# A change to a kernel

A Trainium2 kernel in Tile. Each change is traced through the code before it is run; then its result is given, and at the end why.

## The inputs

From the reference program:

~~~python
D_MODEL = 1024
BATCH = 1
SEQ = 1024
DEPTH = 2
CTX_LEN = 256
GRID_W = 64
NA_HEADS = 4
NA_HEAD_DIM = 64
NA_WIN_ROWS = 8
NA_WIN_COLS = 16
NA_QBLOCK_COLS = 16
NA_KBLOCK_COLS = 32
MLA_HEADS = 4
MLA_NOPE_DIM = 64
MLA_ROPE_DIM = 32
MLA_V_DIM = 64
MLA_Q_RANK = 256
MLA_KV_RANK = 128
MLA_QBLOCK = 128
CM_GROUPS = 4
CM_GROUP_DIM = 64
CM_CHUNK = 128
SC_WIDTH = 256
SC_TAPS = 3
NA_WIDTH = NA_HEADS * NA_HEAD_DIM
MLA_WIDTH = MLA_HEADS * MLA_V_DIM
CM_WIDTH = CM_GROUPS * CM_GROUP_DIM
D_MIX = NA_WIDTH + MLA_WIDTH + CM_WIDTH + SC_WIDTH
IN_SIZES = (NA_WIDTH, NA_WIDTH, NA_WIDTH, NA_WIDTH,
            MLA_Q_RANK, MLA_KV_RANK, MLA_ROPE_DIM, MLA_WIDTH,
            CM_WIDTH, CM_WIDTH, CM_WIDTH,
            SC_WIDTH, SC_WIDTH, SC_WIDTH, SC_WIDTH)
D_IN = sum(IN_SIZES)
IN_SPLIT_POINTS = tuple(int(s) for s in np.cumsum(IN_SIZES)[:-1])
ROPE_BASE = 10000.0
NORM_EPS = 1e-6
NEG_INF = -1e9
kernel_name = "hybrid_headgroup_diffusion_block"
def setup_inputs(seed: int = 0) -> dict:
    key = jax.random.key(seed)
    ks = jax.random.split(key, 24)
    f32 = jnp.float32
    def nrm(k, shape, scale):
        return jax.random.normal(k, shape, f32) * scale
    return {
        "x": nrm(ks[0], (BATCH, SEQ, D_MODEL), 1.0),
        "c": nrm(ks[1], (BATCH, D_MODEL), 1.0),
        "ctx": nrm(ks[2], (BATCH, CTX_LEN, D_MODEL), 1.0),
        "c_ctx": nrm(ks[3], (D_MODEL,), 1.0),
        "norm_g": 1.0 + nrm(ks[4], (DEPTH, D_MODEL), 0.02),
        "w_mod": nrm(ks[5], (DEPTH, D_MODEL, 3 * D_MODEL), 0.5 * D_MODEL ** -0.5),
        "b_mod": nrm(ks[6], (DEPTH, 3 * D_MODEL), 0.01),
        "w_in": nrm(ks[7], (DEPTH, D_MODEL, D_IN), D_MODEL ** -0.5),
        "na_rpb": nrm(ks[8], (DEPTH, NA_HEADS, 2 * NA_WIN_ROWS - 1, 2 * NA_WIN_COLS - 1), 0.1),
        "mla_qn_g": 1.0 + nrm(ks[9], (DEPTH, MLA_Q_RANK), 0.02),
        "mla_w_uq": nrm(ks[10], (DEPTH, MLA_Q_RANK, MLA_HEADS * (MLA_NOPE_DIM + MLA_ROPE_DIM)), MLA_Q_RANK ** -0.5),
        "mla_kvn_g": 1.0 + nrm(ks[11], (DEPTH, MLA_KV_RANK), 0.02),
        "mla_w_ukv": nrm(ks[12], (DEPTH, MLA_KV_RANK, MLA_HEADS * (MLA_NOPE_DIM + MLA_V_DIM)), MLA_KV_RANK ** -0.5),
        "cm_ln_g": 1.0 + nrm(ks[13], (DEPTH, CM_WIDTH), 0.02),
        "cm_w_s": nrm(ks[14], (DEPTH, CM_GROUPS, CM_CHUNK, CM_CHUNK), CM_CHUNK ** -0.5),
        "cm_b_s": 1.0 + nrm(ks[15], (DEPTH, CM_GROUPS, CM_CHUNK), 0.02),
        "sc_w": nrm(ks[16], (DEPTH, SC_TAPS, SC_WIDTH), SC_TAPS ** -0.5),
        "w_out": nrm(ks[17], (DEPTH, D_MIX, D_MODEL), D_MIX ** -0.5),
        "final_g": 1.0 + nrm(ks[18], (D_MODEL,), 0.02),
    }
def setup_inputs(seed=0):
    import zlib
    import numpy as np
    out = dict(_drawn_inputs(seed))
    spreads = {}
    factors = {'ctx': 4.721,
     'norm_g': 6.786,
     'b_mod': 5.656,
     'na_rpb': 64.0,
     'mla_qn_g': 45.49,
     'mla_w_uq': 4.696,
     'mla_kvn_g': 49.529,
     'cm_ln_g': 64.0,
     'cm_b_s': 64.0,
     'final_g': 8.28}
    for name, (base, spread) in spreads.items():
        noise = np.random.default_rng([zlib.crc32(name.encode()), seed]).standard_normal(out[name].shape)
        drawn = base * np.exp(spread * noise) if base else spread * noise
        out[name] = jnp.asarray(drawn.astype(out[name].dtype))
    for name, factor in factors.items():
        out[name] = (out[name] * factor).astype(out[name].dtype)
    return out
~~~

## The kernel

This version passes the check below. Parts that the changes do not touch are left out, as marked.

~~~python
from contextlib import ExitStack
import numpy as np
import concourse.bass as bass
import concourse.tile as tile
from concourse import mybir
from concourse.masks import make_identity
from concourse._compat import with_exitstack
F32 = mybir.dt.float32
F32R = mybir.dt.float32r
AF = mybir.ActivationFunctionType
ALU = mybir.AluOpType
AX = mybir.AxisListType
PSUM = bass.MemoryType.PSUM
DRAM = bass.MemoryType.DRAM
D = 1024
SEQ = 1024
CTX = 256
TOK = SEQ + CTX
DEPTH = 2
# ... lines 20 to 27 left out
KC = D // 128
CHUNKS = ((0, 512), (512, 512), (1024, 256))
# ... lines 30 to 36 left out
BLOCKS = ("cu0", "cu1", "cg0", "cg1", "dc0", "dh0", "db0", "dg0", "dc1", "dh1", "db1", "dg1",
          "ckv0", "cq0", "cq1", "ak0", "ak1", "aq0", "aq1", "bg0", "bg1", "ag0", "ag1")
KCS = (0, 8, 24, 32)
CLS = (0, 1, 1, 2)
V_NG, V_BM, V_QN, V_KV, V_LN, V_SC, V_FG = 0, 8, 32, 34, 35, 37, 43
NV = 51
def _rope_tables():
    nf = 8
    t = np.arange(SEQ)
# ... lines 46 to 51 left out
    c = np.stack([cos, cos], axis=2).reshape(SEQ, 32)
    s = np.stack([-sin, sin], axis=2).reshape(SEQ, 32)
# ... lines 54 to 56 left out
def _bias_index():
    out = np.empty((2, 3, 128, 384), np.int64)
    for half in range(2):
        for cls, cb in enumerate((0, 1, 3)):
            q = np.arange(128)
            r = 8 * half + q // 16
            qc = cb * 16 + q % 16
            i = np.arange(384) // 32
            j = np.arange(384) % 32
            kr = 4 * half + i
            kc = KCS[cb] + j
            rs = np.clip(r - 4, 0, 8)
            cs = np.clip(qc - 8, 0, 48)
            ok = ((kr[None] >= rs[:, None]) & (kr[None] < rs[:, None] + 8)
                  & (kc[None] >= cs[:, None]) & (kc[None] < cs[:, None] + 16))
            ri = kr[None] - r[:, None] + 7
            ci = np.clip(kc[None] - qc[:, None], -15, 15) + 15
            out[half, cls] = np.where(ok, ri * 31 + ci, 15 * 31)
    return out
@with_exitstack
def backbone(ctx: ExitStack, tc: tile.TileContext, a, yT, dbg=None):
    nc = tc.nc
    act, dve, pool, sp = nc.scalar, nc.vector, nc.gpsimd, nc.sync
    dbg = dbg or {}
    const = ctx.enter_context(tc.tile_pool(name="const", bufs=1))
    sb = ctx.enter_context(tc.tile_pool(name="sb", bufs=1))
# ... lines 83 to 96 stand in the diff
        elif len(shape) == 3:
            v = v.rearrange("p (a b c) -> p a b c", a=shape[0], b=shape[1])
        return v
    def PS(tag, shape):
        uid[0] += 1
        n = int(np.prod(shape))
        t = ps.tile([128, 512], F32, tag=tag, name=f"ps{tag}{uid[0]}", bufs={"b": 5, "t": 2, "v": 1}[tag])
        v = t[:, :n]
        if len(shape) == 2:
            v = v.rearrange("p (a b) -> p a b", a=shape[0])
        elif len(shape) == 3:
            v = v.rearrange("p (a b c) -> p a b c", a=shape[0], b=shape[1])
        return v
    def C(name, shape, dt=F32, bufs=1):
        uid[0] += 1
        return const.tile([128] + list(shape), dt, tag=name, name=f"{name}_{uid[0]}", bufs=bufs)
    def after(inst, prev):
        if prev is not None:
# ... lines 115 to 118 left out
    class Pe:
        chained, last = False, None
        def _next(self, m):
            if self.chained:
                after(m, self.last)
                self.last = m
            return m
        def matmul(self, *p, **k):
            return self._next(nc.tensor.matmul(*p, **k))
        def transpose(self, *p, **k):
            return self._next(nc.tensor.transpose(*p, **k))
        def chain(self, on):
            self.chained, self.last = on, None
    pe = Pe()
    def f(ap):
        return ap.bitcast(F32)
    def mm3(out, ops, prev=None):
        n = 3 * len(ops)
        i = 0
        last = None
        for lh, ll, rh, rl in ops:
            for l_, r_ in ((lh, rh), (lh, rl), (ll, rh)):
                m = pe.matmul(out, l_, r_, start=(i == 0), stop=(i == n - 1))
                if i == 0:
                    after(m, prev)
                last = m
                i += 1
        return last
    ident = C("ident", [128])
# ... lines 148 to 187 left out
    def sumsq_add(acc, kc, xa, tag="tmp"):
# ... lines 189 to 191 left out
        else:
            sq = T(tag, [512])
            act.activation(sq[:, :n], xa, AF.Square)
            dve.tensor_tensor(acc[:, :n], acc[:, :n], sq[:, :n], ALU.add)
    def stats_finish(acc, n, more=None):
        nt = n // 128
# ... lines 198 to 226 left out
    def mod_group(l, gi):
# ... lines 228 to 235 left out
        pc = PS("t", [2, 2])
# ... lines 237 to 246 left out
    def mod_group_dve(l, gi):
# ... lines 248 to 256 left out
        pc = T("s", [2, 2, 1])
        dve.tensor_tensor(pc[:, :, :nc_], part[:, :, :nc_, 0:1], part[:, :, :nc_, 1:2], ALU.add)
        mod_store(l, gi, pc[:, :, :, 0], nc_)
    def mod_store(l, gi, pc, nc_=2):
# ... lines 261 to 269 left out
    def split(hi, lo, raw, hi_eng="act", lo_eng="pool"):
        if hi_eng == "act":
            act.copy(hi, raw)
        elif hi_eng == "pool":
            pool.tensor_scalar(hi, raw, 1.0, None, ALU.mult)
        else:
            dve.tensor_copy(hi, raw)
        (pool if lo_eng == "pool" else dve).tensor_tensor(lo, raw, f(hi), ALU.subtract)
    def w_load(src):
        raw = T("wr", [1024])
        sp.dma_start(raw, src)
        return raw
    def w_block(src, scale=None, raw=None, **k):
        if raw is None:
            raw = w_load(src)
        hi, lo = T("wh", [1024], F32R), T("wl", [1024], F32R)
        if scale is None:
            split(hi, lo, raw, **k)
        else:
            act.activation(hi, raw, AF.Copy, scale=scale)
            dve.scalar_tensor_tensor(lo, raw, scale, f(hi), ALU.mult, ALU.subtract)
        return hi.rearrange("p (k n) -> p k n", k=8), lo.rearrange("p (k n) -> p k n", k=8)
    def w_tok(src, ncol, tags=("wh", "wl")):
        out = []
        for hf in range(2):
            th, tl = tags if hf else ("st", "st")
            hi, lo = T(th, [4, ncol], F32R), T(tl, [4, ncol], F32R)
            for q in range(2):
                raw = T("wr", [2, ncol])
                sp.dma_start(raw, src[hf][:, q * 2 * ncol:(q + 1) * 2 * ncol].rearrange("p (k n) -> p k n", k=2))
                split(hi[:, 2 * q:2 * q + 2, :], lo[:, 2 * q:2 * q + 2, :], raw)
            out.append((hi, lo))
        return lambda kc, hl: out[kc // 4][hl][:, kc % 4, :]
# ... lines 303 to 306 left out
        for kc in range(KC):
            h_one(m, c, kc, cond, n, bc, H)
    def h_one(m, c, kc, cond, n, bc, H):
        if c < 2:
            H[c, kc] = T("g", [2, 512], F32R)
            hi, lo = H[c, kc][:, 0, :], H[c, kc][:, 1, :]
        else:
# ... lines 314 to 316 left out
            hi, lo = t[:, kc % 2, 0, :], t[:, kc % 2, 1, :]
        xa = xap(kc, c)
        tmp = T("tmp", [512])[:, :n]
        dve.scalar_tensor_tensor(tmp, xa, m["A"][:, kc, cond:cond + 1], bc, ALU.mult, ALU.mult)
        act.activation(hi, tmp, AF.Identity, bias=m["B"][:, kc, cond:cond + 1])
# ... lines 322 to 324 left out
    def layer(l, H):
        last = l == DEPTH - 1
        v = vecs[l]
        def hap(c, kc, hl):
            if c < 2:
                return H[c, kc][:, hl, :]
            return H[c, kc - kc % 2][:, kc % 2, hl, :]
# ... lines 332 to 338 left out
        scr = {k: dr.tile(s, F32, name=f"scr_{k}{l}", tag=f"scr_{k}{l}") for k, s in
# ... lines 340 to 342 left out
        def map_(fc, c):
            if c < 2:
                if (fc, c) not in M:
                    M[fc, c] = T("x", [512])
                return M[fc, c]
            if (fc // 2, 2) not in M:
                M[fc // 2, 2] = T("x", [2, 256])
            return M[fc // 2, 2][:, fc % 2, :]
        all_chunks = (0, 1, 2) if not last else (0, 1)
        def proj(name, chunks, evac, scale=None):
            b_ = BLOCKS.index(name)
            hi, lo = w_block(a["wtb"][l, b_], scale, first_raw.get((l, b_)))
            for c in chunks:
                p = PS("b", [CHUNKS[c][1]])
                mm3(p, [(hi[:, kc, :], lo[:, kc, :], hap(c, kc, 0), hap(c, kc, 1)) for kc in range(KC)])
                evac(c, p)
            if fillers:
                fillers.pop(0)()
        def gate(c, p, fc):
            n = CHUNKS[c][1]
            sg = T("tmp", [512])[:, :n]
            act.activation(sg, p, AF.Silu)
            m = map_(fc, c)
            pool.tensor_tensor(m, m, sg, ALU.mult)
# ... lines 367 to 370 left out
        def cu(c):
            for j, (hi, lo) in enumerate(cuw):
                p = PS("b", [CHUNKS[c][1]])
                mm3(p, [(hi[:, kc, :], lo[:, kc, :], hap(c, kc, 0), hap(c, kc, 1)) for kc in range(KC)])
                act.activation(map_(4 + j, c), p, AF.Gelu)
        vns = {}
        def cv_tokens(c):
            nt = CHUNKS[c][1] // 128
            vns[c] = T("g", [nt, 4, 64])
            for i in range(nt):
                t = c * 4 + i
                p = PS("b", [256])
                mm3(p, [(htok(t, kc, 0), htok(t, kc, 1), wcv(kc, 0), wcv(kc, 1)) for kc in range(KC)])
                gv = T("v1", [4, 64])
# ... lines 385 to 392 left out
                dve.tensor_scalar(ve, mv[:, :, 1], EPS, None, ALU.add)
                r = rstd_of(ve, 4)
                for g in range(4):
                    dve.tensor_scalar(vns[c][:, i, g, :], gv[:, g, :], mv[:, g, 0:1], r[:, g:g + 1],
                                      ALU.subtract, ALU.mult)
        def cv_gate(c):
            nt = CHUNKS[c][1] // 128
            for j in range(2):
                sgp = PS("b", [nt, 128])
                for i in range(nt):
                    for g in (2 * j, 2 * j + 1):
                        pe.matmul(sgp[(g % 2) * 64:(g % 2) * 64 + 64, i, :], vns[c][:, i, g, :], wsT[:, g, :],
                                  start=True, stop=True)
                t2 = T("tmp", [nt, 128])
                dve.scalar_tensor_tensor(t2, sgp, v[:, V_LN + j:V_LN + j + 1],
                                         bs[:, j, :].unsqueeze(1).to_broadcast([128, nt, 128]), ALU.mult, ALU.add)
                m = map_(4 + j, c).rearrange("p (t n) -> p t n", n=128)
                pool.tensor_tensor(m, m, t2, ALU.mult)
        if l == 0:
            for c in all_chunks:
                cu(c)
            for _ in range(2):
                fillers.pop(0)()
        wcv = early.get(l) or w_tok(a["wcv"][l], 256)
        for c in all_chunks:
            if l > 0:
                cu(c)
# ... lines 420 to 470 stand in the diff
            sq = T("tmp", [512])[:, :n]
            act.activation(sq, p, AF.Square)
            raw = T("tmp", [512])[:, :n]
            act.activation(raw, p, AF.Copy, scale=v[:, V_KV:V_KV + 1])
            pss = PS("t", [nt, 2])
            for i in range(nt):
                pe.matmul(pss[:, i, :], sq[:, i * 128:(i + 1) * 128], ones, start=True, stop=True)
            ve = T("s", [nt])
            dve.tensor_scalar(ve, pss[:, :, 0], 1.0 / 128, EPS, ALU.mult, ALU.add)
            pb = bcast_rows(rstd_of(ve, nt), nt)
            dve.tensor_tensor(raw, raw, pb, ALU.mult)
            st = T("st", [2, 512], F32R)[:, :, :n]
# ... lines 483 to 505 stand in the diff
            for c in all_chunks:
                nt = CHUNKS[c][1] // 128
                pss = PS("t", [nt, 2])
                for i in range(nt):
                    pe.matmul(pss[:, i, :], cqsq[c][:, i * 128:(i + 1) * 128], ones, start=True, stop=True)
                dve.tensor_scalar(ve[:, c * 4:c * 4 + nt], pss[:, :, 0], 1.0 / 256, EPS, ALU.mult, ALU.add)
            r = rstd_of(ve, nq)
            sm = float(np.float32(96) ** np.float32(-0.5))
            dve.tensor_scalar(rq[:, 0, :nq], r, sm, None, ALU.mult)
            dve.tensor_scalar(rq[:, 1, :nq], r, -sm, None, ALU.mult)
        def k_evac(c, p, j):
            o, n = CHUNKS[c]
            st = T("st", [2, 512], F32R)[:, :, :n]
# ... lines 519 to 526 stand in the diff
                s0 = st[:, 0, :].rearrange("p (b r n) -> p b r n", b=4, r=8)
                s1 = st[:, 1, :].rearrange("p (b r n) -> p b r n", b=4, r=8)
            else:
                pv_, s0, s1 = p, st[:, 0, :], st[:, 1, :]
# ... lines 531 to 572 stand in the diff
            sp.dma_start(raw, a["wuq"][l])
            hi, lo = T("wr", [2, 512], F32R), T("wr", [2, 512], F32R)
            for k in range(2):
                s_ = v[:, V_QN + k:V_QN + k + 1]
                act.activation(hi[:, k, :], raw[:, k * 512:(k + 1) * 512], AF.Copy, scale=s_)
                dve.scalar_tensor_tensor(lo[:, k, :], raw[:, k * 512:(k + 1) * 512], s_, f(hi[:, k, :]),
                                         ALU.mult, ALU.subtract)
            up["q"] = hi, lo
            raw = T("st", [512])
            sp.dma_start(raw, a["wukv"][l])
            t = T("g", [2, 512], F32R)
            split(t[:, 0, :], t[:, 1, :], raw)
            up["k"] = t[:, 0, :], t[:, 1, :]
            for c in (2, 0, 1):
                o, n = CHUNKS[c]
                ck[c] = T("g", [2, n], F32R)
                pool.dma_start(ck[c], scr["ck"][:, :, o:o + n].rearrange("h p n -> p h n"))
            for c in (0, 1) if last else (2, 0, 1):
                o, n = CHUNKS[c]
                if c == 2:
                    t = T("g", [2, 2, n], F32R)
                for j in range(2):
                    cq[c, j] = t[:, j] if c == 2 else T("g", [2, n], F32R)
                    pool.dma_start(cq[c, j], scr["cq"][:, j * 128:(j + 1) * 128, o:o + n].rearrange("h p n -> p h n"))
        ev = [0]
        def evac(dst, src):
            ev[0] += 1
            if ev[0] % 2 == 0:
                dve.tensor_copy(dst, src)
            else:
                act.copy(dst, src)
        def row_sums(rs, nq_):
            ssum = T("s", [nq_, 2, 1])
            dve.tensor_reduce(ssum, rs, AX.X, ALU.add)
            rc = T("s", [nq_, 2, 1])
            dve.reciprocal(rc, ssum)
            rb = T("tmp", [nq_, 2, 64])
            dve.tensor_copy(rb, rc.to_broadcast([128, nq_, 2, 64]))
            return rb
        def normalise(rb, nq_, m_view, pv, shape3=None):
            pb = PS("t", [nq_ * 128])
            for q in range(nq_):
                pe.transpose(pb[:, q * 128:(q + 1) * 128], rb[:, q].rearrange("p h n -> p (h n)"), ident)
            g = T("tmp", [nq_ * 128])
            gv = g if shape3 is None else g.rearrange(shape3[0], **shape3[1])
            pbv = pb if shape3 is None else pb.rearrange(shape3[0], **shape3[1])
# ... lines 619 to 622 left out
        def mla_keys(pair):
# ... lines 624 to 626 left out
            for c in (2, 0, 1):
                o, n = CHUNKS[c]
                p = PS("b", [n])
                s_ = slice(pair * 128, pair * 128 + 128)
# ... lines 631 to 639 left out
        def mla_values():
            ukh, ukl = up["k"]
            for c in range(3):
                nt = CHUNKS[c][1] // 128
                vt = T("g", [nt, 256])
                for i in range(0, nt, 2):
                    p = PS("b", [2, 256])
                    prev = None
                    for k in range(2):
                        s_ = slice((i + k) * 128, (i + k + 1) * 128)
# ... lines 650 to 652 left out
        class Mla:
            def __init__(self, pair, q0, cidx, keys):
                self.pair, self.q0, self.cidx, self.keys = pair, q0, cidx, keys
                self.o = q0 - CHUNKS[cidx][0]
                self.ks = [8, 9] + (list(range(8)) if len(keys) > 1 else [])
                self.P, self.pts = {}, {}
            def prep(self):
# ... lines 660 to 665 left out
                for h in range(2):
                    s_ = slice((2 * pair + h) * 128, (2 * pair + h + 1) * 128)
# ... lines 668 to 678 left out
            def scores(self, h, t):
# ... lines 680 to 682 left out
                st = {}
                def product(i):
                    c = keys[i]
                    K, Q = Ks[self.pair], self.Q
                    if i == 0:
                        st["mx"], st["sps"] = T("s", [len(keys)]), []
                    s_ = PS("b", [CHUNKS[c][1]])
                    mm3(s_, [(Q[:, 0, h, qs], Q[:, 1, h, qs], K[h, c][:, 0, :], K[h, c][:, 1, :])])
                    dve.reduce_max(st["mx"][:, i:i + 1], s_, AX.X)
                    st["sps"].append(s_)
                    if i + 1 == len(keys):
                        softmax()
                def softmax():
# ... lines 696 to 703 left out
                    pc = T("pc", [256])
# ... lines 705 to 712 left out
            def transpose(self, n):
                kk = self.ks[n]
                pt_ = PS("t", [2, 256])
                for h in range(2):
                    for t in range(2):
                        pe.transpose(pt_[:, h, t * 128:(t + 1) * 128], self.P[h, t, kk], ident)
                self.pts[n] = T("pt", [2, 256])
                evac(self.pts[n], pt_)
            def values(self, n):
# ... lines 722 to 724 left out
                for h in range(2):
                    hh = 2 * self.pair + h
# ... lines 727 to 756 left out
        class Na:
            groups = {}
            def __init__(self, half, pair, cb):
                self.half, self.pair, self.cb = half, pair, cb
                self.PT = {}
            def group(self):
                k = (self.half, self.pair)
                if k not in self.groups:
                    qd = []
                    for h in range(2):
                        hh = 2 * self.pair + h
# ... lines 768 to 775 left out
            def prep(self):
                if self.cb == 2:
                    self.bt = na_units[na_units.index(self) - 1].bt
                    return
                self.bt = T("st", [2, 384])
                sp.dma_start(self.bt, a["nab"][l, 2 * self.pair:2 * self.pair + 2, self.half, CLS[self.cb]]
                             .rearrange("h p n -> p h n"))
            def scores(self):
                half, pair, cb = self.half, self.pair, self.cb
                qs = slice(cb * 128, cb * 128 + 128)
                st = {}
# ... lines 787 to 800 left out
                def context():
                    g = self.group()
                    qd, rs, mx, pl, pc = g["qd"], g["rs"], st["mx"], self.pl, self.pc
                    s_ = PS("b", [2, 256])
# ... lines 805 to 820 left out
            def transpose(self, n):
                js = self.jobs[n]
                pt_ = PS("t", [len(js), 128])
                for k, (i, h) in enumerate(js):
                    src = (self.pl[:, h, i * 128:i * 128 + 128] if i < 3
                           else self.pc[h][:, (i - 3) * 128:(i - 2) * 128])
                    pe.transpose(pt_[:, k, :], src, ident)
                self.PT[n] = T("pt", [len(js), 128])
                evac(self.PT[n], pt_)
            def values(self, n):
# ... lines 831 to 834 left out
                for k, (i, h) in enumerate(self.jobs[n]):
                    hh = 2 * self.pair + h
# ... lines 837 to 860 left out
        class Both:
            def __init__(self, small, large):
                self.small, self.large = small, large
            def prep(self):
                self.small.prep()
                self.large.prep()
# ... lines 867 to 877 left out
        class NaCtx:
            def __init__(self, pair):
                self.pair = pair
                self.P = {}
            def prep(self):
                self.qd = T("st", [2, 2, 256], F32R)
                for hl in range(2):
                    for dup in range(2):
                        pool.dma_start(self.qd[dup * 64:dup * 64 + 64, hl],
                                       scr["q"][hl, self.pair * 128:self.pair * 128 + 128, 1024:1280]
                                       .rearrange("(h p) n -> p h n", p=64))
                self.rs = T("s", [2, 2, 1])
            def scores(self, t):
                s_ = PS("b", [2, 256])
# ... lines 892 to 901 left out
                pc = [T("pc", [256]) for _ in range(2)]
# ... lines 903 to 908 left out
            def steps(self):
                pts = {}
                def transpose(kk):
                    pt_ = PS("t", [2, 256])
                    for h in range(2):
                        for t in range(2):
                            pe.transpose(pt_[:, h, t * 128:(t + 1) * 128], self.P[t][h][:, kk * 128:(kk + 1) * 128],
                                         ident)
                    pts[kk] = T("pt", [2, 256])
                    evac(pts[kk], pt_)
                def first():
                    transpose(0)
                    transpose(1)
                def second():
                    pv = PS("v", [256])
                    for kk in range(2):
                        for h in range(2):
                            hh = 2 * self.pair + h
# ... lines 927 to 948 left out
        def out_block(fb, chunks, w=None, **k):
            hi, lo = w or w_block(a["wout"][l, fb], **k)
            rows = slice(fb * 128, fb * 128 + 128)
            for key in chunks:
# ... lines 953 to 971 left out
                if not last and c < 2:
                    sp.dma_start(x1[rows, o:o + n], xa)
                if key == (1, 256, 256) and fb == 7:
                    more[key] = T("tmp", [512])
# ... lines 976 to 978 left out
                if last:
                    act.activation(xa, xa, AF.Copy, scale=v[:, V_FG + fb:V_FG + fb + 1])
        def finish(key):
            c, s0, n = key
            bc = stats_finish(accs[key], n, more.get(key))
            if not last:
                make_h(l + 1, c, bc, Hn)
                return
            o = CHUNKS[c][0] + s0
            if n == 256:
                for i in range(4):
                    xa = xs[i, key]
                    (pool if i == 0 else dve).tensor_tensor(xa, xa, bc.unsqueeze(1).to_broadcast([128, 2, n]), ALU.mult)
                    (sp, act)[i % 2].dma_start(yT[i * 256:i * 256 + 256, o:o + n].rearrange("(k p) n -> p k n", p=128), xa)
                return
            for fb in range(8):
                xa = x[fb, c]
                (pool if fb % 3 == 2 else dve).tensor_tensor(xa, xa, bc, ALU.mult)
                sp.dma_start(yT[fb * 128:fb * 128 + 128, o:o + n], xa)
        na_units = [Na(half, pair, cb) for half in range(2) for pair in range(2) for cb in range(4)]
        units = []
        for pair in range(2):
            for qb in range(4):
                un = Mla(pair, qb * 256, qb // 2, (0, 1, 2))
                units.append(Both(Mla(pair, 1024, 2, (2,)), un) if qb == 0 and not last else un)
        n0 = len(units)
        units += na_units if last else [Both(NaCtx(i), un) if i < 2 else un for i, un in enumerate(na_units)]
        k0 = (0, 0, 512)
        fetch = {"kc": na_ctx_keys, "vc": na_ctx_values}
        for i in range(4):
            fetch[f"k{i}"] = lambda i=i: na_keys(i)
            fetch[f"v{i}"] = lambda i=i: na_values(i)
            fetch[f"q{i}"] = na_units[4 * i].group
        before = {}
        for at, names in LOADS:
            before.setdefault(n0 + at, []).extend(fetch[n] for n in names.split())
        behind = {na_units[5]: [lambda: merged(0, FCS[:4])], na_units[6]: [lambda: merged(0, FCS[4:6])],
                  na_units[7]: [lambda: merged(0, FCS[6:7])], na_units[8]: [lambda: merged(0, FCS[7:])]}
        for fb in range(8):
            behind.setdefault(na_units[8 + fb], []).append(lambda fb=fb: out_block(fb, [k0], hi_eng="pool"))
# ... lines 1019 to 1030 stand in the diff
            if u + 1 < len(units):
                ps_.insert(len(ps_) // 2 if u + 1 < n0 else 0, units[u + 1].prep)
            queue += ps_
            ends.append(len(queue))
        ahead = [min(e + LEAD + 1, ends[-1]) if u + 1 < n0 else ends[min(u + 1, len(units) - 1)]
                 for u, e in enumerate(ends)] + [ends[-1]]
        at = 0
        def scores_to(n):
            nonlocal at
            while at < n:
# ... lines 1041 to 1043 left out
        mla_values()
        mla_keys(1)
        pe.chain(True)
        for u, un in enumerate(units):
            for fn in before.get(u, []):
                fn()
            scores_to(ahead[u])
            steps = un.steps()
            for k, step in enumerate(steps):
# ... lines 1053 to 1058 stand in the diff
            ks2 = [(1, 0, 512), (2, 0, 256)]
            for fb in range(8):
                out_block(fb, ks2, lo_eng="dve")
                if fb == 0:
                    finish(k0)
                if fb == EARLY:
                    early[l + 1] = w_tok(a["wcv"][l + 1], 256, ("g", "g"))
            for k in ks2:
                finish(k)
        else:
            ws = {fb: (T("g", [1024], F32R), T("g", [1024], F32R)) for fb in range(8)}
            raws = [T(("wr", "wh", "wl")[fb % 3], [1024]) for fb in range(8)]
            for fb in range(8):
                sp.dma_start(raws[fb], a["wout"][l, fb])
            for i in range(2):
                k = (1, 256 * i, 256)
                for fb in range(8):
                    if i == 0:
                        split(*ws[fb], raws[fb], lo_eng="dve" if fb % 2 == 0 else "pool")
                    out_block(fb, [k], [t.rearrange("p (k n) -> p k n", k=8) for t in ws[fb]])
                    if fb == 0:
                        finish(k0 if i == 0 else (1, 0, 256))
            finish((1, 256, 256))
        return Hn
    layer_vecs(0)
    bcs = []
    def x_stats(c):
        n = CHUNKS[c][1]
        acc = T("pt", [512])
        for kc in range(KC):
            sumsq_add(acc, kc, xap(kc, c), "pt")
# ... lines 1090 to 1095 stand in the diff
            load_x(i)
        elif kind == "m":
            mod_load(0, i)
        elif kind == "w":
            raws[0, i] = w_load(a["wtb"][0, i])
        elif kind == "s":
            x_stats(i)
        elif kind == "g":
            mod_group(0, i)
# ... lines 1105 to 1110 stand in the diff
    tabc = C("tabc", [1])
    sp.dma_start(tabc, a["tabc"])
    cond_rows()
    x1 = dr.tile([D, SEQ], F32, name="x1", tag="x1")
    layer_vecs(1)
    todo_mod = [(0, gi) for gi in range(8, 12)] + [(1, gi) for gi in range(12)]
    def mod_filler(i):
        if i > 0:
            mod_group_dve(*todo_mod[i - 1])
# ... lines 1120 to 1122 left out
    for l in range(DEPTH):
        H = layer(l, H)
def _layout(i):
# ... lines 1126 to 1133 left out
    for l in range(DEPTH):
# ... lines 1135 to 1139 left out
        for j in range(2):
            vec[l, :, V_SC + 3 * j:V_SC + 3 * j + 3] = i["sc_w"][l][:, j * 128:(j + 1) * 128].T
# ... lines 1142 to 1198 left out
~~~

## The check

Each version is built for the chip and then run in the instruction-level simulator with its race detector on. The run must end, and the outputs must be finite and agree with the reference within bounds. A version can fail by a data race, a semaphore race, a deadlock, NaN or inf, wrong values, a read of memory that it has not written, or a refusal by the build. The simulator fills memory that was never written with NaN and refuses most reads of bytes that still belong to an earlier tile. Tile gives a tile its slot at its first write; tiles of one tag take their slots in the order in which the code first writes them, while other ready work may be reordered; a deadlock over slots is found when the kernel is built.

## Change 1, to the kernel above

~~~diff
--- before.py
+++ after.py
@@ -83,14 +83,24 @@
     ps = ctx.enter_context(tc.tile_pool(name="ps", bufs=1, space=PSUM))
     dr = ctx.enter_context(tc.tile_pool(name="dr", bufs=1, space=DRAM))
     uid = [0]
-    BUFS = {"x": 20, "g": 24, "wr": 2, "wh": 2, "wl": 2, "st": 2, "tmp": 6, "pt": 6, "v1": 3, "pc": 8, "s": 12}
+    home = {}
+    class Phase:
+        def __init__(self, name, tags):
+            self.cm, self.tags = tc.tile_pool(name=name, bufs=1, reuse_waits="tile"), tags
+            p = self.cm.__enter__()
+            home.update({t: p for t in tags})
+        def close(self):
+            for t in self.tags:
+                del home[t]
+            self.cm.__exit__(None, None, None)
+    BUFS = {"x": 20, "g": 24, "wr": 2, "wh": 2, "wl": 2, "st": 2, "tmp": 6, "pt": 6, "v1": 3, "pc": 8, "s": 12, "o": 4}
     SIZE = {"x": 512, "g": 1024, "wr": 1024, "wh": 1152, "wl": 1152, "st": 1152, "tmp": 512, "pt": 512,
-            "v1": 256, "pc": 256, "s": 40}
+            "v1": 256, "pc": 256, "s": 40, "o": 1024}
     def T(tag, shape, dt=F32):
         uid[0] += 1
         n = int(np.prod(shape))
         assert n <= SIZE[tag], (tag, shape)
-        t = sb.tile([128, SIZE[tag]], dt, tag=tag, name=f"{tag}{uid[0]}", bufs=BUFS[tag])
+        t = home.get(tag, sb).tile([128, SIZE[tag]], dt, tag=tag, name=f"{tag}{uid[0]}", bufs=BUFS[tag])
         v = t[:, :n]
         if len(shape) == 2:
             v = v.rearrange("p (a b) -> p a b", a=shape[0])
@@ -420,51 +430,22 @@
             cv_tokens(c)
             if c > 0:
                 cv_gate(c - 1)
-        cv_tail = [lambda: cv_gate(all_chunks[-1])]
-        for j in range(2):
-            proj(f"cg{j}", all_chunks, lambda c, p: gate(c, p, 4 + j))
-            while cv_tail:
-                cv_tail.pop()()
-        for j in range(2):
-            fc = 6 + j
-            w = [v[:, V_SC + 3 * j + i:V_SC + 3 * j + i + 1] for i in range(3)]
-            proj(f"dc{j}", all_chunks, lambda c, p: act.copy(map_(fc, c), p))
-            zl = T("g", [1024])
-            zc = None if last else T("tmp", [256])
-            def conv_in(c, p):
-                z = zl[:, c * 512:(c + 1) * 512] if c < 2 else zc
-                dve.tensor_tensor(z, p, map_(fc, c), ALU.mult)
-            proj(f"dh{j}", all_chunks, conv_in)
-            for c in all_chunks:
-                n = CHUNKS[c][1]
-                o, z, zn = (c * 512, zl, 1024) if c < 2 else (0, zc, 256)
-                m = map_(fc, c)
-                pool.tensor_scalar(m, z[:, o:o + n], w[1], None, ALU.mult)
-                s = 1 if o == 0 else 0
-                dve.scalar_tensor_tensor(m[:, s:], z[:, o + s - 1:o + n - 1], w[0], m[:, s:], ALU.mult, ALU.add)
-                e = n - 1 if o + n == zn else n
-                dve.scalar_tensor_tensor(m[:, :e], z[:, o + 1:o + 1 + e], w[2], m[:, :e], ALU.mult, ALU.add)
-            def mulb(c, p):
-                m = map_(fc, c)
-                dve.tensor_tensor(m, p, m, ALU.mult)
-            proj(f"db{j}", all_chunks, mulb)
-            proj(f"dg{j}", all_chunks, lambda c, p: gate(c, p, fc))
         def spill(dst, src):
             sp.dma_start(dst, src)
-        wav = w_tok(a["wav"][l], 288)
         KR = T("tmp", [10, 32])
         tabt = T("tmp", [2, 8, 32])
         sp.dma_start(tabt, a["tabt"])
-        for t in range(10):
+        def av_tile(t, wav):
             p = PS("b", [288])
             mm3(p, [(htok(t, kc, 0), htok(t, kc, 1), wav(kc, 0), wav(kc, 1)) for kc in range(KC)])
             sv = T("v1", [256])
             act.copy(sv, p[:, :256])
             spill(scr["v"][t * 128:(t + 1) * 128, :], sv)
             dve.tensor_copy(KR[:, t, :], p[:, 256:288])
-        for cb in range(4):
-            spill(scr["vw"][cb].rearrange("(r c) n -> r c n", c=32),
-                  scr["v"][:SEQ, :].rearrange("(r c) n -> r c n", c=64)[:, KCS[cb]:KCS[cb] + 32, :])
+        def av_windows():
+            for cb in range(4):
+                spill(scr["vw"][cb].rearrange("(r c) n -> r c n", c=32),
+                      scr["v"][:SEQ, :].rearrange("(r c) n -> r c n", c=64)[:, KCS[cb]:KCS[cb] + 32, :])
         def ckv_evac(c, p):
             o, n = CHUNKS[c]
             nt = n // 128
@@ -483,23 +464,20 @@
             act.copy(st[:, 0, :], raw)
             dve.tensor_tensor(st[:, 1, :], raw, f(st[:, 0, :]), ALU.subtract)
             spill(scr["ck"][:, :, o:o + n].rearrange("h p n -> p h n"), f(st))
-        proj("ckv0", (0, 1, 2), ckv_evac)
         rq = C("rq", [2, 10], bufs=2)
         def cq_evac(c, p, j):
             o, n = CHUNKS[c]
-            sq = T("tmp" if j else "x", [512])[:, :n]
-            if j == 0:
-                cqsq[c] = sq
+            second = c in cqsq
+            sq = T("tmp" if second else "x", [512])[:, :n]
+            cqsq.setdefault(c, sq)
             act.activation(sq, p, AF.Square)
             st = T("st", [2, 512], F32R)[:, :, :n]
             act.copy(st[:, 0, :], p)
             dve.tensor_tensor(st[:, 1, :], p, f(st[:, 0, :]), ALU.subtract)
             spill(scr["cq"][:, j * 128:(j + 1) * 128, o:o + n].rearrange("h p n -> p h n"), f(st))
-            if j:
+            if second:
                 pool.tensor_tensor(cqsq[c], cqsq[c], sq, ALU.add)
         cqsq = {}
-        for j in range(2):
-            proj(f"cq{j}", all_chunks, lambda c, p: cq_evac(c, p, j))
         def cq_stats():
             nq = 8 if last else 10
             ve = T("s", [10])[:, :nq]
@@ -519,8 +497,11 @@
             act.copy(st[:, 0, :], p)
             dve.tensor_tensor(st[:, 1, :], p, f(st[:, 0, :]), ALU.subtract)
             spill(scr["k"][:, j * 128:(j + 1) * 128, o:o + n].rearrange("h p n -> p h n"), f(st))
-        def q_evac(c, p, j):
+        def q_evac(c, p, j, scale=1.0):
             o, n = CHUNKS[c]
+            if scale != 1.0:
+                p, raw = T("tmp", [512]), p
+                act.activation(p, raw, AF.Copy, scale=scale)
             st = T("st", [2, 512], F32R)[:, :, :n]
             if c < 2:
                 pv_ = p.rearrange("p (r b n) -> p b r n", r=8, b=4)
@@ -531,42 +512,206 @@
             act.copy(s0, pv_)
             dve.tensor_tensor(s1, pv_, f(s0), ALU.subtract)
             spill(scr["q"][:, j * 128:(j + 1) * 128, o:o + n].rearrange("h p n -> p h n"), f(st))
-        KRd = T("g", [8, 128])
-        KRc = T("tmp", [2, 128])
-        krt = T("tmp", [2, 8, 32])
-        k5 = KR[:, 0:8, :].rearrange("p t (a h n) -> p (t a) h n", a=2, h=2)
-        s5 = tabt[:, 1, :, :].rearrange("p t (a h n) -> p (t a) h n", a=2, h=2)
-        d5 = krt[:, 1, :, :].rearrange("p t (a h n) -> p (t a) h n", a=2, h=2)
-        pool.tensor_tensor(krt[:, 0, :, :], KR[:, 0:8, :], tabt[:, 0, :, :], ALU.mult)
-        for hh in range(2):
-            pool.tensor_tensor(d5[:, :, hh, :], k5[:, :, 1 - hh, :], s5[:, :, hh, :], ALU.mult)
-        for i in range(4):
-            pool.tensor_tensor(KRd[:, :, i * 32:(i + 1) * 32], krt[:, 0, :, :], krt[:, 1, :, :], ALU.add)
-            pool.tensor_copy(KRc[:, :, i * 32:(i + 1) * 32], KR[:, 8:10, :])
-        for j in range(2):
-            proj(f"ak{j}", (0, 1, 2), lambda c, p: k_evac(c, p, j))
-            if j == 0:
-                cq_stats()
-        for c in range(3):
-            o, n = CHUNKS[c]
-            nt = n // 128
-            pk = PS("t", [nt, 128])
-            for i in range(nt):
-                pe.transpose(pk[:, i, :], KRd[:, c * 4 + i, :] if c < 2 else KRc[:, i, :], ident)
-            st = T("st", [2, 512], F32R)[:, :, :n]
-            act.copy(st[64:128, 0, :], pk[64:128])
-            dve.tensor_tensor(st[64:128, 1, :], pk[64:128], f(st[64:128, 0, :]), ALU.subtract)
-            spill(scr["kr"][:, :, o:o + n].rearrange("h p n -> p h n"), f(st[64:128]))
-        for j in range(2):
-            proj(f"aq{j}", all_chunks, lambda c, p: q_evac(c, p, j), scale=0.125)
-        for j in range(2):
-            proj(f"bg{j}", all_chunks, lambda c, p: act.activation(map_(2 + j, c), p, AF.Silu))
-        agw = [w_block(a["wtb"][l, BLOCKS.index(f"ag{j}")]) for j in range(2)]
+        def kr_rotate():
+            KRd = [T("x", [4, 128]) for _ in range(2)]
+            KRc = T("tmp", [2, 128])
+            krt = T("tmp", [2, 8, 32])
+            k5 = KR[:, 0:8, :].rearrange("p t (a h n) -> p (t a) h n", a=2, h=2)
+            s5 = tabt[:, 1, :, :].rearrange("p t (a h n) -> p (t a) h n", a=2, h=2)
+            d5 = krt[:, 1, :, :].rearrange("p t (a h n) -> p (t a) h n", a=2, h=2)
+            pool.tensor_tensor(krt[:, 0, :, :], KR[:, 0:8, :], tabt[:, 0, :, :], ALU.mult)
+            for hh in range(2):
+                pool.tensor_tensor(d5[:, :, hh, :], k5[:, :, 1 - hh, :], s5[:, :, hh, :], ALU.mult)
+            for i in range(4):
+                for c in range(2):
+                    pool.tensor_tensor(KRd[c][:, :, i * 32:(i + 1) * 32], krt[:, 0, 4 * c:4 * c + 4, :],
+                                       krt[:, 1, 4 * c:4 * c + 4, :], ALU.add)
+                pool.tensor_copy(KRc[:, :, i * 32:(i + 1) * 32], KR[:, 8:10, :])
+            return KRd, KRc
+        def kr_transpose(KRd, KRc):
+            for c in range(3):
+                o, n = CHUNKS[c]
+                nt = n // 128
+                pk = PS("t", [nt, 128])
+                for i in range(nt):
+                    pe.transpose(pk[:, i, :], KRd[c][:, i, :] if c < 2 else KRc[:, i, :], ident)
+                st = T("st", [2, 512], F32R)[:, :, :n]
+                act.copy(st[64:128, 0, :], pk[64:128])
+                dve.tensor_tensor(st[64:128, 1, :], pk[64:128], f(st[64:128, 0, :]), ALU.subtract)
+                spill(scr["kr"][:, :, o:o + n].rearrange("h p n -> p h n"), f(st[64:128]))
+        nop = [0]
+        def w_op(raw):
+            t = T(("wh", "wl")[nop[0] % 2], [2, 512], F32R)
+            nop[0] += 1
+            split(t[:, 0, :], t[:, 1, :], raw)
+            return t.rearrange("p h (k n) -> p h k n", k=4)
+        R = {}
+        def right_sums(i):
+            t = {}
+            for k, (c, kc) in enumerate(((0, i), (1, i), (1, i + 4), (0, i + 4))):
+                t[k] = T("x", [512])
+                (pool if k == 3 else dve).tensor_tensor(t[k], f(H[c, kc][:, 0, :]), f(H[c, kc][:, 1, :]), ALU.add)
+            R["11", i], R["21", i], R["22", i] = H[0, i], H[0, i + 4], H[1, i + 4]
+            for name, o, p_, q_ in (("1", 0, 1, 0), ("3", 1, 2, 1), ("2", 2, 2, 0), ("4", 3, 3, 2)):
+                dve.tensor_tensor(t[o], t[p_], t[q_], ALU.subtract)
+                r = R[name, i] = T("o" if i < 2 and name in "23" else "g", [2, 512], F32R)
+                split(r[:, 0, :], r[:, 1, :], t[o], lo_eng="dve" if name in "12" else "pool")
+        def product(p, w, name, first=True):
+            n = 0
+            for i in range(4):
+                r = R[name, i]
+                for wl_, rl_ in ((0, 0), (0, 1), (1, 0)):
+                    pe.matmul(p, w[:, wl_, i, :], r[:, rl_, :], start=first and n == 0, stop=n == 11,
+                              skip_group_check=True)
+                    n += 1
+        def proj2(base, evac, mid=None):
+            r = {}
+            for j in range(2):
+                for k in range(2):
+                    r[j, k] = T("x", [512])
+                    sp.dma_start(r[j, k], a["wtb"][l, BLOCKS.index(f"{base}{j}")][:, k * 512:(k + 1) * 512])
+            q = T("wr", [2, 512])
+            a11, a12 = w_op(r[0, 0]), w_op(r[0, 1])
+            dve.tensor_tensor(q[:, 1, :], r[0, 0], r[1, 0], ALU.subtract)
+            dve.tensor_tensor(r[1, 0], r[1, 0], r[1, 1], ALU.add)
+            dve.tensor_tensor(q[:, 0, :], r[1, 0], r[0, 0], ALU.subtract)
+            dve.tensor_tensor(r[0, 1], r[0, 1], q[:, 0, :], ALU.subtract)
+            s2, s1 = w_op(q[:, 0, :]), w_op(r[1, 0])
+            x_, y_ = PS("b", [512]), PS("b", [512])
+            product(x_, a11, "11")
+            m1 = T("tmp", [512])
+            act.copy(m1, x_)
+            product(y_, a12, "21")
+            dve.tensor_tensor(m1, y_, m1, ALU.add)
+            evac(0, m1, 0)
+            s3 = w_op(q[:, 1, :])
+            product(x_, s2, "2", False)
+            u2 = T("tmp", [512])
+            act.copy(u2, x_)
+            s4 = w_op(r[0, 1])
+            z_ = PS("b", [512])
+            product(z_, s1, "1")
+            z5 = T("tmp", [512])
+            dve.tensor_copy(z5, z_)
+            if mid is not None:
+                mid()
+            a22 = w_op(r[1, 1])
+            product(x_, s3, "3", False)
+            dve.tensor_tensor(z5, x_, z5, ALU.add)
+            evac(1, z5, 1)
+            product(z_, s4, "22", False)
+            dve.tensor_tensor(u2, z_, u2, ALU.add)
+            evac(1, u2, 0)
+            product(x_, a22, "4", False)
+            evac(0, x_, 1)
+        def block_c(name, c, evac):
+            hi, lo = w_block(a["wtb"][l, BLOCKS.index(name)])
+            p = PS("b", [CHUNKS[c][1]])
+            mm3(p, [(hi[:, kc, :], lo[:, kc, :], hap(c, kc, 0), hap(c, kc, 1)) for kc in range(KC)])
+            evac(c, p)
+        def standard():
+            cv_tail = [lambda: cv_gate(all_chunks[-1])]
+            for j in range(2):
+                proj(f"cg{j}", all_chunks, lambda c, p: gate(c, p, 4 + j))
+                while cv_tail:
+                    cv_tail.pop()()
+            for j in range(2):
+                fc = 6 + j
+                w = [v[:, V_SC + 3 * j + i:V_SC + 3 * j + i + 1] for i in range(3)]
+                proj(f"dc{j}", all_chunks, lambda c, p: act.copy(map_(fc, c), p))
+                zl = T("g", [1024])
+                zc = None if last else T("tmp", [256])
+                def conv_in(c, p):
+                    z = zl[:, c * 512:(c + 1) * 512] if c < 2 else zc
+                    dve.tensor_tensor(z, p, map_(fc, c), ALU.mult)
+                proj(f"dh{j}", all_chunks, conv_in)
+                for c in all_chunks:
+                    n = CHUNKS[c][1]
+                    o, z, zn = (c * 512, zl, 1024) if c < 2 else (0, zc, 256)
+                    m = map_(fc, c)
+                    pool.tensor_scalar(m, z[:, o:o + n], w[1], None, ALU.mult)
+                    s = 1 if o == 0 else 0
+                    dve.scalar_tensor_tensor(m[:, s:], z[:, o + s - 1:o + n - 1], w[0], m[:, s:], ALU.mult, ALU.add)
+                    e = n - 1 if o + n == zn else n
+                    dve.scalar_tensor_tensor(m[:, :e], z[:, o + 1:o + 1 + e], w[2], m[:, :e], ALU.mult, ALU.add)
+                def mulb(c, p):
+                    m = map_(fc, c)
+                    dve.tensor_tensor(m, p, m, ALU.mult)
+                proj(f"db{j}", all_chunks, mulb)
+                proj(f"dg{j}", all_chunks, lambda c, p: gate(c, p, fc))
+            wav = w_tok(a["wav"][l], 288)
+            for t in range(10):
+                av_tile(t, wav)
+            av_windows()
+            proj("ckv0", (0, 1, 2), ckv_evac)
+            for j in range(2):
+                proj(f"cq{j}", all_chunks, lambda c, p: cq_evac(c, p, j))
+            kr = kr_rotate()
+            for j in range(2):
+                proj(f"ak{j}", (0, 1, 2), lambda c, p: k_evac(c, p, j))
+                if j == 0:
+                    cq_stats()
+            kr_transpose(*kr)
+            for j in range(2):
+                proj(f"aq{j}", all_chunks, lambda c, p: q_evac(c, p, j), scale=0.125)
+            for j in range(2):
+                proj(f"bg{j}", all_chunks, lambda c, p: act.activation(map_(2 + j, c), p, AF.Silu))
+        def paired():
+            right_sums(0)
+            right_sums(1)
+            cv_gate(1)
+            proj("ckv0", (2, 1, 0), ckv_evac)
+            for j in range(2):
+                block_c(f"ak{j}", 2, lambda c, p: k_evac(c, p, j))
+            wav = w_tok(a["wav"][l], 288)
+            for t in (8, 9, 4, 5, 6, 7):
+                av_tile(t, wav)
+            right_sums(2)
+            right_sums(3)
+            for t in range(4):
+                av_tile(t, wav)
+            av_windows()
+            kr = kr_rotate()
+            proj2("cg", lambda c, p, j: gate(c, p, 4 + j))
+            kr_transpose(*kr)
+            proj2("dc", lambda c, p, j: act.copy(map_(6 + j, c), p))
+            z = {}
+            def conv_in(c, p, j):
+                z[j, c] = T("x", [512])
+                dve.tensor_tensor(z[j, c], p, map_(6 + j, c), ALU.mult)
+            proj2("dh", conv_in)
+            for j in range(2):
+                w = [v[:, V_SC + 3 * j + i:V_SC + 3 * j + i + 1] for i in range(3)]
+                for c in range(2):
+                    m = map_(6 + j, c)
+                    pool.tensor_scalar(m, z[j, c], w[1], None, ALU.mult)
+                    for d, s_, k in ((m[:, 1:], z[j, c][:, :511], 0), (m[:, :511], z[j, c][:, 1:], 2),
+                                     (m[:, 0:1], z[j, 0][:, 511:], 0) if c else (m[:, 511:], z[j, 1][:, 0:1], 2)):
+                        dve.scalar_tensor_tensor(d, s_, w[k], d, ALU.mult, ALU.add)
+            def mulb(c, p, j):
+                m = map_(6 + j, c)
+                dve.tensor_tensor(m, p, m, ALU.mult)
+            proj2("db", mulb)
+            proj2("dg", lambda c, p, j: gate(c, p, 6 + j))
+            proj2("cq", cq_evac)
+            proj2("ak", k_evac)
+            cq_stats()
+            proj2("aq", lambda c, p, j: q_evac(c, p, j, 0.125))
+            proj2("bg", lambda c, p, j: act.activation(map_(2 + j, c), p, AF.Silu))
+        agw = []
+        def ag_weights():
+            agw.extend(w_block(a["wtb"][l, BLOCKS.index(f"ag{j}")]) for j in range(2))
         def ag(c):
             for j, (hi, lo) in enumerate(agw):
                 p = PS("b", [CHUNKS[c][1]])
                 mm3(p, [(hi[:, kc, :], lo[:, kc, :], hap(c, kc, 0), hap(c, kc, 1)) for kc in range(KC)])
                 act.activation(map_(j, c), p, AF.Silu)
+        if last:
+            ph = Phase("prj", ("o",))
+            paired()
+        else:
+            standard()
+            ag_weights()
         ck, cq, up = {}, {}, {}
         def mla_load():
             raw = T("st", [1024])
@@ -1019,12 +1164,16 @@
         order = (0, 1) if last else (2, 0, 1)
         if last:
             mla_load()
-        for c in order[:-1]:
-            ag(c)
-            if c == 2:
-                mla_load()
-        units[0].prep()
-        ag(order[-1])
+            proj2("ag", lambda c, p, j: act.activation(map_(j, c), p, AF.Silu), units[0].prep)
+            ph.close()
+        else:
+            for c in order[:-1]:
+                ag(c)
+                if c == 2:
+                    mla_load()
+            units[0].prep()
+            ag(order[-1])
+        ph = Phase("att", ("pt", "pc"))
         queue, ends = [], []
         for u, un in enumerate(units):
             ps_ = un.pieces()
@@ -1053,6 +1202,7 @@
                 step()
                 scores_to(ahead[u] + (ahead[u + 1] - ahead[u]) * (k + 1) // len(steps))
         pe.chain(False)
+        ph.close()
         merged(1)
         if not last:
             merged(2, range(8))
@@ -1090,6 +1240,7 @@
         bcs.append(stats_finish(acc, n))
     H = {}
     raws = {}
+    ph = Phase("begin", ("pt",))
     for op in STARTUP:
         kind, i = op[0], int(op[1])
         if kind == "x":
@@ -1105,6 +1256,7 @@
         else:
             for c in map(int, op[2:]):
                 h_one(mod[0], c, i, 0 if c < 2 else 1, CHUNKS[c][1], bcs[c], H)
+    ph.close()
     first_raw = raws
     tab = C("tab", [1024])
     sp.dma_start(tab, a["tab"])
~~~

### Trace

1. Hunks in diff order.
   - Allocator: `Phase` pools; new tag "o" (4 slots of 4 KiB). "pt" and "pc" move out of `sb` into the phases "begin" and "att"; "o" lives in "prj".
   - Projections: the old inline code moves into `standard()`. `av_tile` and `av_windows` become functions.
   - `cq_evac`: "second" is now decided by `c in cqsq`. `q_evac` gains a scaled copy in "tmp".
   - New: `kr_rotate`/`kr_transpose` (KRd in two "x" tiles), `w_op` (wh/wl alternating), `right_sums` (x, o, g), `product` (PSUM accumulation with `start=False`), `proj2` (4 "x", 1 "wr", 3 "tmp", 3 "b" banks), `paired()` for l = 1, `ag_weights`.
   - Before attention: for `last`, `mla_load()` and then `proj2("ag", ...)` with `units[0].prep` as `mid`. Phase "att" opens after it and closes after the chain ends. Phase "begin" surrounds startup.

2. Space. "pt" is 6 x 2 KiB = 12 KiB and "pc" is 8 x 1 KiB = 8 KiB, 20 KiB in all, formerly permanent. The phases follow one another and need 12, 16 and 20 KiB. Nothing grows.

3. Is the seven-product algebra right? With b11 = (0,i), b12 = (1,i), b22 = (1,i+4), b21 = (0,i+4), the loop gives "1" = b12-b11, "3" = b22-b12, "2" = b22-"1", "4" = b21-"2". The left side gives S1 = a21+a22, S2 = S1-a11, S3 = a11-a21, S4 = a12-S2.
   - Chunk 0, j 0: a11·b11 + a12·b21.
   - x_ after S2: U2 = P1+P6. z5 = U2+P7+P5 is chunk 1, j 1.
   - u2 = U2+P5+P3 is chunk 1, j 0.
   - x_ + a22·"4" is chunk 0, j 1.
   
   All four are the Winograd identities. `r[0, 1]` is overwritten after `w_op(r[0, 1])` has read it as a12, a write-after-read that Tile orders.

4. Does `start=False` after a read add correctly? `product(x_, a11, "11")` begins with start and covers all 512 columns on 128 partitions of its own bank. The Trainium skill's page on PSUM says that engine reads leave the has_written bits alone and that a matmul without the first flag adds where the bit is set. The sum continues in x_, and likewise in z_.

5. `cq_evac` is called in the order (0,0), (1,1), (1,0), (0,1) as (chunk, j). Each chunk's first call stores an "x" tile; the second makes a "tmp" tile and adds. Both halves are summed before `cq_stats()`.

6. Convolution seams: for c = 0 the third term adds z[j,1][:, 0:1] into column 511 with w[2]; for c = 1 it adds z[j,0] column 511 into column 0 with w[0]. This matches the old 1024-wide window.

7. "g", 24 slots, layer 1. H for chunks 0 and 1 holds 16. The context H tiles (`hap` pairs two kc, so 4 tiles; their allocation is left out) would make 20. With vns[1] that is 21 at `right_sums(0)`. The first two calls put only "1" and "4" in "g", 4 tiles; the last waits for vns[1], which `cv_gate(1)` releases without needing a "g" slot. Later calls add 8. Meanwhile the context tiles go after av tile 9, and H[1,0..3] after av tiles 4..7 and their sums. Steady state: 12 H + 12 R = 24. It fits, full until "ag".

8. "x", 20 slots: dh needs M 8 + z 4 + r 4 = 16; ag needs M 12 + r 4, growing to 20. It fits. "tmp" in cg: KRc, m1, u2, z5 and sg make 5 of 6.

9. "wr", 2 slots. Who holds them at `proj2("ag", ...)`? For `last`, `mla_load()` precedes it, and its body has `hi, lo = T("wr", [2, 512], F32R), T("wr", [2, 512], F32R)`, both written by `act.activation(hi[:, k, :] ...` and `dve.scalar_tensor_tensor(lo[:, k, :] ...`, then kept by `up["q"] = hi, lo`. That takes both slots. Next comes `q = T("wr", [2, 512])` in `proj2`, first written by `dve.tensor_tensor(q[:, 1, :], r[0, 0], r[1, 0], ALU.subtract)`. This is a third "wr" tile, later in code, so it must wait until hi or lo has had its last read.
   Before the change `agw` was built before `mla_load()`, so `ag` needed no "wr"; `standard()` followed by `ag_weights()` keeps that for l = 0. Only the last layer loses it.

10. When is `up["q"]` last read? The body of `Mla.prep` is partly left out, but `up["q"]` is the up-projection weight for the queries, and each of the 8 Mla units builds its own Q from `cq`. Even its first possible reader, `units[0].prep`, is called as `mid()` inside `proj2`, and the other units follow in the attention. The release thus falls on work later in code than q.

11. Can that later work be reordered ahead of q, since other tags may progress?
    - Products "11" and "21" need only a11 and a12. They free 8 "g" slots, and `mla_load` takes exactly 8: the wukv tile, 3 ck and 4 cq. Key, value and P tiles then lack slots while the remaining 16 "g" tiles (R and H[1,4..7]) await products of ag.
    - `u2 = T("tmp", [512])` is first written after `product(x_, s2, "2", False)`, and s2 comes from q. Every later "tmp" tile, such as those in `row_sums` and `normalise`, queues behind it.
    - s2 is a "wh" tile from q, so later "wh" tiles queue too.
    - "att" takes the space of "o", whose R tiles "2" and "3" are read by ag's products. The softmax's `T("pc", [256])` cannot be written until q's product has run.
    
    Eight units' Q tiles of 1024 elements ([2,2,256] by the index `Q[:, 0, h, qs]`) would have to exist at once with no attention finished, and no tag has that room free. The cycle is q → release of hi/lo → all Mla preps → slots held by ag's products → s2 → q.

12. Does an earlier `proj2` meet this? In cg through bg, each q is released after S3 is split and `w_tok` raws are transient, so two slots rotate. Only "ag" is caught.

13. Other new accesses: `kr_transpose` reads KRd written by Pool; `q_evac` reads its scaled copy after ACT writes it; Pool never touches PSUM, since in `gate` it multiplies sg and m, both SBUF. These stand.

14. Weighing: algebra, PSUM accumulation and the g and x counts hold. The third "wr" tile in `proj2("ag")` behind two held for the whole MLA phase closes a slot cycle on every schedule. The forecast is a deadlock found when the kernel is built; what stays uncertain is the hidden body of `Mla.prep`.

Verdict before the run: it deadlocks (chance of passing: 7 in 100).

### Result

The version deadlocked.

~~~text
DeadlockException: Deadlock detected!
Tile wr2246_10977 (needed by I-10984, InstTensorTensor from kernel.py::575) is waiting for a slot of tag 'wr' of pool 'sb' (bufs=2); all of that tag's slots are held by wr2231_10944, wr2232_10945.
Tile g2260_11060 (needed by I-11067, InstDMACopy from kernel.py::783) is waiting for a slot of tag 'g' of pool 'sb' (bufs=24); all of that tag's slots are held by g1789_8270, g1791_8275, g1793_8280, g1795_8285, g1909_8916, g1912_8928, g1917_8940, g1920_8952, g1992_9413, g1993_9417, g1994_9421, g1995_9425, g2000_9437, g2001_9441, g2002_9445, g2003_9449, g2234_10952, g2235_10955, g2236_10957, g2237_10959, g2238_10961, g2239_10963, g2240_10965, g2241_10967.
If the tiles on a line above must be live at the same time, raise bufs= for their tag or give some of them another tag.
  line 1348, in kernel: build(nc, arrays)
  line 1341, in build: with tile.TileContext(nc, schedule_with_timeline_sim=True) as tc:
~~~

## Trying a fix

Step 9 found it: `wr2246` is the third "wr" tile, `q` of `proj2("ag", ...)`, and `wr2231` and `wr2232` are `hi` and `lo` of `mla_load()`. The second line, `g2260`, follows from it: 16 slots await ag's products, 8 hold `mla_load` tiles. `q` needs a tag whose slots come free through earlier code.

~~~diff
--- before.py
+++ after.py
@@ -571,5 +571,5 @@
                     r[j, k] = T("x", [512])
                     sp.dma_start(r[j, k], a["wtb"][l, BLOCKS.index(f"{base}{j}")][:, k * 512:(k + 1) * 512])
-            q = T("wr", [2, 512])
+            q = T("st", [2, 512])
             a11, a12 = w_op(r[0, 0]), w_op(r[0, 1])
             dve.tensor_tensor(q[:, 1, :], r[0, 0], r[1, 0], ALU.subtract)
~~~

Both raw "st" tiles of `mla_load` go without `q`, since products "11" and "21" free its "g" slots. 1024 elements fit in 1152, and no space is added. In `cq`, `ak` and `aq` the evacuation shares the 2 "st" slots with `q`, but `q` ends at the split of `s3`, before the second evacuation. The left-out body of `Mla.prep` may still close a cycle over "g" or "wh", which keeps some doubt. Chance of passing: 82 in 100.

The patched version passed the check.

The run confirms that moving `q` to "st" breaks the slot cycle, and that neither "g" nor "wh" closes another; the patched version was not run on a chip. The patch cures the fault for the check and keeps every part of the change. Its cost is that `q` now shares two "st" slots with the staging tiles of `cq`, `ak` and `aq`. Holding `q` in two "x" tiles of 512 would also keep it out of "wr", but that variant was not run.

## Why change 1 failed

The deciding rule is the stated one: tiles of one tag are first written in code order, so a tile cannot overtake an earlier one whose release depends on it. Before the change the `ag` weights were built ahead of `mla_load()`, and `ag` took no "wr" tile while the query weights held both slots.

On a chip. The build stops while the instructions are being ordered, so no program exists and nothing reaches a chip.

The trace in hindsight. The forecast was right. Step 9 decided it, and step 11's count of "g" tiles fits the holders listed. One detail of step 11 is false: "s2 is a "wh" tile from q". Nine earlier `proj2` calls make 63 `w_op` tiles, so in ag a11 is "wl", a12 "wh" and s2 "wl"; the cycle does not turn on it. Steps 10 and 11 rested on left-out lines of `Mla.prep` for the last readers and the Q tiles, and on a guess that "att" takes the space of "o". Steps 3 to 8 raised no fault, and the patched version keeps that code and passed.

To carry over. When a change makes a call allocate a temporary from a tag with few slots, list which tiles of that tag are already held at the call. Check that, if no slot is free, at least one of them is released without waiting for the helper's own results.
